# A change to a kernel

A Trainium2 kernel in raw Bass. Each change is traced through the code before it is run; then its result is given, and at the end why.

## The inputs

From the reference program:

~~~python
D_MODEL = 1024
BATCH = 1
SEQ = 512
DEPTH = 2
HEAD_DIM = 64
D_RNN = D_MODEL // 2
H_RNN = D_RNN // HEAD_DIM
RNN_BLOCK = D_RNN // H_RNN
CONV_W = 4
RG_C = 8.0
H_FOX = (D_MODEL // 2) // HEAD_DIM
FOX_W = H_FOX * HEAD_DIM
H_SB = D_MODEL // HEAD_DIM
SB_W = H_SB * HEAD_DIM
D_FF = 11 * D_MODEL // 4
Q_BLOCK = 128
RMS_EPS = 1e-6
N_EVEN = (DEPTH + 1) // 2
N_ODD = DEPTH // 2
HY_IN = 2 * D_RNN + 3 * FOX_W + H_FOX
HY_MIX = D_RNN + FOX_W
DEPTH_2 = 1
GRID_W = 64
CTX_LEN = 256
CHUNK = 128
RET_HEADS = 4
RET_DK = 128
RET_DV = 128
ML_HEADS = 4
ML_DH = 128
RET_W = RET_HEADS * RET_DK
RET_VW = RET_HEADS * RET_DV
ML_W = ML_HEADS * ML_DH
N_ML_GATES = 4 * ML_HEADS
FFN_HIDDEN = -((-8 * D_MODEL) // (3 * 256)) * 256
ROPE_BASE = 10000.0
EPS = 1e-6
IN_WIDTHS = (RET_W, RET_W, RET_VW, RET_VW, ML_W, ML_W, ML_W, ML_W, N_ML_GATES, D_MODEL, D_MODEL)
IN_COLS = sum(IN_WIDTHS)
_drawn_inputs = setup_inputs
def setup_inputs(seed=0):
    out = dict(first_inputs(seed))
    for name, value in second_inputs(seed + 1).items():
        if name != "x":
            out[name + "_2"] = value
    return out
def setup_inputs(seed=0):
    import zlib
    import numpy as np
    out = dict(_drawn_inputs(seed))
    spreads = {}
    factors = {'rg_gate_b': 8.0,
     'fox_qk_norm': 4.487,
     'b_ada_2': 2.796,
     'norm1_gain_2': 7.507,
     'norm2_gain_2': 8.0,
     'final_gain_2': 2.834}
    for name, (base, spread) in spreads.items():
        noise = np.random.default_rng([zlib.crc32(name.encode()), seed]).standard_normal(out[name].shape)
        drawn = base * np.exp(spread * noise) if base else spread * noise
        out[name] = __import__('jax').numpy.asarray(drawn.astype(out[name].dtype))
    for name, factor in factors.items():
        out[name] = (out[name] * factor).astype(out[name].dtype)
    return out
~~~

## The kernel

This version passes the check below. Parts that the changes do not touch are left out, as marked.

~~~python
from contextlib import ExitStack
import numpy as np
import concourse.bass as bass
from concourse import mybir
P = 128
D, S, SC = 1024, 512, 256
KT = D // P
FF = 2816
FT = FF // P
UNIT = 2048
UC = 256
FOXH, SBH, HD = 8, 16, 64
# ... lines 13 to 72 left out
V_CTX, V_RET, V_PREP, V_ML = 8, 15, 18, 21
# ... lines 74 to 86 left out
def build(nc, A):
    ctx = ExitStack()
    with ctx:
# ... lines 90 to 238 left out
                    sp.wait_ge(T["w_lo"].sem, 2 * i + s + 1)
                    load(s, 2 * i + s + 2)
            for k, unit in enumerate(HY_UNITS):
                sp.wait_ge(T["w_lo"].sem, U_HY + k - 1)
# ... lines 243 to 248 left out
                    sp.wait_ge(T["w_lo"].sem, 2 * i + (U_HYO + s - 1))
# ... lines 250 to 252 left out
                sp.wait_ge(T["w_lo"].sem, U_SB + before if before > 0 else U_SB - 1 + k)
# ... lines 254 to 258 left out
                sp.wait_ge(T["w_lo"].sem, U_SBO)
# ... lines 260 to 262 left out
                    sp.wait_ge(T["w_lo"].sem, 2 * i + (U_SBO + s + 1))
                    load((U_SBO + s) % 2, 2 * i + (U_SBO + s + 2))
            for k, unit in enumerate(B2_UNITS):
                sp.wait_ge(T["w_lo"].sem, U_B2 + k - 1)
# ... lines 267 to 270 left out
                    sp.wait_ge(T["w_lo"].sem, 2 * i + (u1 + s - 1))
# ... lines 272 to 321 left out
        def _(act):
# ... lines 323 to 471 left out
            def prepare(k):
                split(U_HY + k + 1)
# ... lines 474 to 653 left out
            def prepare(k):
                split(U_B2 + k + 1)
# ... lines 656 to 712 left out
            for k in range(V_RET):
# ... lines 714 to 719 left out
                if k == V_RET - 2:
                    decay(0)
            for h in range(NH):
                if h:
                    decay(h)
                    take(V_RET + h - 1)
                act.wait_ge(T["rt_st"].sem, h + 1)
                act.activation(rw["ST"][:, :, :].rearrange("p d v -> p (d v)"), PS[:, 2, 0:2 * P], ACT.Copy).then_inc(*T["rt_stc"].up())
                if h:
                    prepare(V_RET + h)
# ... lines 730 to 833 left out
        def _(dve):
            st, sm = T["dve_step"], T["small"]
            def split_lo(slot, u):
                dve.wait_ge(T["w_hi"].sem, u + 1)
                dve.tensor_tensor(WL[slot][:, :], RAW[slot][:, :], f32(WH[slot][:, :]), ALU.subtract).then_inc(*T["w_lo"].up())
# ... lines 839 to 1005 left out
                    dve.wait_ge(T["w_hi"].sem, 1)
                    dve.tensor_tensor(WL[0][:, 1024:2048], RAW[0][:, 1024:2048], f32(WH[0][:, 1024:2048]), ALU.subtract).then_inc(*T["w_lo"].up())
# ... lines 1008 to 1038 left out
            def prepare(k):
                split(U_HY + k + 1)
# ... lines 1041 to 1237 left out
                ahead = [U_SB + k for k in SB_AHEAD[q]]
                n = 3 * q + 3 if q + 1 < SBH // 2 else None
                sb_soft(2 * q, n)
                sb_soft(2 * q + 1)
                if q:
                    sb_low(q - 1)
                for u in ahead[:-1]:
                    split(u)
                if n:
                    take_step(n + 1)
                split(ahead[-1])
                if n:
                    take_step(n + 2)
            sb_low(SBH // 2 - 1)
            residual(RES["sb"], U_SBO, 1, False, 1.0, "ffn3", ahead=U_SBO + 1)
            def context_squares():
                step(dve.memset(SSC, 0.0))
                for t_ in range(KT):
                    dve.wait_ge(T["csq"].sem, t_ + 1)
                    dve.tensor_tensor(SSC, SSC, SQC(t_), ALU.add).then_inc(*T["css_acc"].up())
                    dve.wait_ge(*T["css_acc"].now())
            def context(c):
                def scaled(t_):
                    if t_ >= 2:
                        dve.wait_ge(T["ch_ready"].sem, t_ - 1)
                    dve.scalar_tensor_tensor(SQC(t_), b2["CT"][:, t_, :], CSC[:, 1, t_:t_ + 1], RINC, ALU.mult, ALU.mult).then_inc(*T["cht"].up())
                if c == 10:
                    dve.wait_ge(T["crms"].sem, 1)
                    dve.wait_ge(T["ss_acc"].sem, 8 * (RES["ffn3"] + 1) + 6)
                    scaled(0)
                    for t_ in range(KT):
                        if t_ + 1 < KT:
                            scaled(t_ + 1)
                        dve.wait_ge(T["chh"].sem, t_ + 1)
                        dve.scalar_tensor_tensor(hc["HCL"][:, t_, :], SQC(t_), MOD[:, t_, 1:2], f32(hc["HCH"][:, t_, :]), ALU.add,
                                                 ALU.subtract).then_inc(*T["ch_ready"].up())
            ffn(3, tail=context_squares, aside=context)
            def prepare(k):
                split(U_B2 + k + 1)
            prepare(0)
            MX, SM, KS = rw["MX"], rw["SM"], rw["KS"]
            def decay(h):
                if h == 0:
                    dve.wait_ge(T["const_in"].sem, 16 * 10)
                else:
                    dve.wait_ge(T["rt_sm"].sem, TB * h)
                step(dve.tensor_scalar(MX[:, :], rw["REL"][:, :], LGS[:, 12 + h:13 + h], None, ALU.mult))
                dve.scalar_tensor_tensor(MX[:, :], rw["REL"][:, :], LGS[:, h:h + 1], MX[:, :], ALU.mult, ALU.min).then_inc(*T["rt_e"].up())
            def decayed(h):
                dve.wait_ge(T["rt_x"].sem, h + 1)
                step(dve.tensor_tensor(MX[:, 384:512], MX[:, 384:512], IDENT[:, :], ALU.add))
                dve.wait_ge(T["rt_ce"].sem, h + 1)
                if h:
                    dve.wait_ge(T["rt_st"].sem, h)
                for k in range(4):
                    last = dve.tensor_scalar(KS[:, k, :], b2["CRK"][:, k % 2, P * h:P * h + P], TE[:, k:k + 1], None, ALU.mult)
                last.then_inc(*T["rt_ks"].up())
                for d_ in range(2):
                    dve.wait_ge(T["rt_qx"].sem, 2 * h + d_ + 1)
                    dve.tensor_tensor(rw["QF"][:, d_, :], rw["QF"][:, d_, :], b2["RQ"][:, h, :], ALU.mult).then_inc(*T["rt_q"].up())
            def kept_sums(h):
                dve.wait_ge(T["rt_sq"].sem, h + 1)
                dve.tensor_reduce(SUMS[:, 4 * h:4 * h + 4], SSACC[:, :].rearrange("p (t c) -> p t c", c=P), AX, ALU.add).then_inc(*T["rt_ss"].up())
            for k in range(V_RET):
                name, i = B2_VISITS[k][1]
                if k == 0:
                    normed = norm(N_NORM["norm1"], lambda kt: CSC[:, 0, kt:kt + 1], lambda kt: MOD[:, kt, 0:1])
                if name in ("rq", "rk"):
                    dve.wait_ge(T["const_in"].sem, 16 * 10)
                    for m in range(2):
                        q = b2[name.upper()][:, 2 * i + m, :]
                        if m == 0:
                            dve.wait_ge(T["rope_sw"].sem, T["rot_in"].n + 1)
                            T["rot_in"].n += 1
                        else:
                            dve.wait_ge(T["evac"].sem, ev(k))
                        step(dve.tensor_tensor(b2["SW"][:, 0, :], b2["SW"][:, 0, :], b2["ROPE"][:, 1, :], ALU.mult))
                        step(dve.tensor_tensor(q, q, b2["ROPE"][:, 0, :], ALU.mult))
                        dve.tensor_tensor(q, q, b2["SW"][:, 0, :], ALU.add).then_inc(*T["rope_done"].up())
                if k == V_RET - 2:
# ... lines 1318 to 1324 stand in the diff
                if h:
                    decay(h)
                    decayed(h)
                    kept_sums(h - 1)
                    dve.wait_ge(T["rt_o"].sem, h)
# ... lines 1330 to 1335 stand in the diff
            dve.wait_ge(T["rt_out"].sem, NH)
            dve.scalar_tensor_tensor(mw["AB"][0:36, :], FG[0:36, :], -1.0, FG[0:36, :], ALU.mult, ALU.max).then_inc(*T["ml_abs"].up())
            step(dve.memset(F[0:64, :], 0.0))
            step(dve.memset(GM[0:64, :], 0.0))
            step(dve.memset(ONE[0:36, :], 1.0))
            kept_sums(NH - 1)
            dve.wait_ge(T["ml_ln"].sem, 1)
            step(dve.scalar_tensor_tensor(FG[0:36, :], FG[0:36, :], 0.0, mw["AB"][0:36, :], ALU.min, ALU.subtract))
            def both_scans(dst, src, op):
                for rows, c, x, end in ((slice(0, 4), (lambda t: t[0:4, 0:SC]), (lambda t: t[0:4, SC:SC + S]), dst[0:4, SC - 1:SC]),
                                        (slice(32, 36), (lambda t: t[32:36, 0:SC][:, ::-1]), (lambda t: t[32:36, SC:SC + S][:, ::-1]), dst[32:36, 0:1])):
                    step(dve.tensor_tensor_scan(c(dst), ONE[rows, 0:SC], c(src), 0.0, ALU.mult, op))
                    step(dve.tensor_tensor_scan(x(dst), ONE[rows, 0:S], x(src), end, ALU.mult, op))
            both_scans(F, FG, ALU.add)
            step(dve.tensor_tensor(IG[0:36, :], IG[0:36, :], F[0:36, :], ALU.subtract))
            both_scans(GM, IG, ALU.max)
            dve.tensor_tensor(F[0:36, :], F[0:36, :], GM[0:36, :], ALU.add).then_inc(*T["ml_rows"].up())
            prepare(V_PREP + 1)
            dve.wait_ge(T["ml_bh"].sem, 1)
            dve.tensor_tensor(mx["GB"][64:128, 0:S], GM[0:64, SC:SC + S], f32(mx["GB"][0:64, 0:S]), ALU.subtract)
            dve.tensor_tensor(mx["GB"][64:128, S:S + 2], GM[0:64, 0:SC:SC - 1], f32(mx["GB"][0:64, S:S + 2]), ALU.subtract).then_inc(*T["ml_bl"].up())
            def ctx_keys(k):
                dve.wait_ge(T["ml_ws"].sem, k + 1)
                if k >= 2:
                    dve.wait_ge(T["ml_c0"].sem, k - 1)
                for c in range(2):
                    last = dve.tensor_scalar(mw["KS"][:, k % 2, c, :], b2["CMK"][:, c, P * (k // 2):P * (k // 2) + P], WS[:, k, c:c + 1], None, ALU.mult)
                last.then_inc(*T["ml_ks"].up())
            def own_keys(k):
                d_, r = k % 2, 32 * (k % 2) + k // 2
                dve.wait_ge(T["ml_off"].sem, k + 1)
                for j in range(TB):
                    t = slice(P * j, P * j + P)
                    last = dve.scalar_tensor_tensor(WM(k)[:, j, t], PS[:, gate_bank(k), t], mw["GCOL"][:, 2 + j, r:r + 1], mw["MSK"][:, d_, :],
                                                    ALU.add, ALU.add)
                last.then_inc(*T["ml_diag"].up())
            ctx_keys(0)
            ctx_keys(1)
            dve.wait_ge(T["const_in"].sem, 16 * 13)
            own_keys(0)
            prepare(V_PREP + 2)
            for k in range(2, 2 * NH):
                ctx_keys(k)
            prepare(V_PREP + 3)
            own_keys(1)
            def divided(h, d_):
                k, r = 2 * h + d_, 32 * d_ + h
                den, y = DEN[:, 4 * d_:4 * d_ + 4], heads_of(b2["MQ"], h)
                dve.wait_ge(T["ml_num"].sem, k + 1)
                step(dve.scalar_tensor_tensor(den, NUM[:, :, P], -1.0, mw["EXPM"][:, :, r], ALU.mult, ALU.max))
                step(dve.tensor_tensor(den, NUM[:, :, P], den, ALU.max))
                step(dve.reciprocal(den, den))
                for t in range(TB):
                    if d_ == 0:
                        last = dve.tensor_scalar(y[:, t, :], NUM[:, t, 0:P], den[:, t:t + 1], None, ALU.mult)
                    else:
                        if t == 0:
                            dve.wait_ge(T["ml_h"].sem, k)
                        last = dve.scalar_tensor_tensor(y[:, t, :], NUM[:, t, 0:P], den[:, t:t + 1], y[:, t, :], ALU.mult, ALU.add)
                last.then_inc(*T["ml_h"].up())
            def gated_out(h):
                dve.wait_ge(T["evac"].sem, ev(V_ML + h // 2))
                dve.wait_ge(T["ml_h"].sem, 2 * h + 2)
                y = heads_of(b2["MQ"], h)
                dve.tensor_tensor(y, y, mw["MO"][:, :, P * h:P * h + P], ALU.mult).then_inc(*T["hn_in"].up())
            def head_sums(h):
                dve.wait_ge(T["hn_sq"].sem, h + 1)
                dve.tensor_reduce(SUMS[:, 16 + 4 * h:20 + 4 * h], SSACC[:, :].rearrange("p (t c) -> p t c", c=P), AX, ALU.add)\
                    .then_inc(*T["hn_ss"].up())
            def inter(h, d_):
                dve.wait_ge(T["ml_w"].sem, 2 * h + d_ + 1)
                if h:
                    dve.wait_ge(T["ml_num"].sem, 2 * h + d_ - 1)
                dve.tensor_tensor(mw["QW"][:, d_, :], b2["MQ"][:, h, :], SQT[:, d_, :], ALU.mult).then_inc(*T["ml_qw"].up())
            def weighted(h, j):
                dve.wait_ge(T["ml_s"].sem, TB * h + j + 1)
                for d_ in range(2):
                    lo, hi = span(d_, j)
                    w = WM(2 * h + d_)
                    last = dve.tensor_tensor(w[:, j, lo:hi], PS[:, j % 2, lo:hi], w[:, j, lo:hi], ALU.mult)
# ... lines 1416 to 1500 left out
        def _(pe):
# ... lines 1502 to 1553 left out
                            pe.wait_ge(T["w_lo"].sem, 1)
# ... lines 1555 to 1558 left out
                        pe.wait_ge(T["w_lo"].sem, 2 * i + (u0 + s + 1))
# ... lines 1560 to 1578 left out
                        pe.wait_ge(T["w_lo"].sem, 2 * len(chunks) * i + (u + 1))
# ... lines 1580 to 1596 left out
                pe.wait_ge(T["w_lo"].sem, u + 1)
# ... lines 1598 to 1628 left out
                    pe.wait_ge(T["w_lo"].sem, u + 1)
# ... lines 1630 to 1726 left out
            pe.wait_ge(T["w_lo"].sem, U_HYO + 1)
# ... lines 1728 to 1741 left out
                    pe.wait_ge(T["w_lo"].sem, U_SB + k + 1)
# ... lines 1743 to 1795 left out
                    pe.wait_ge(T["w_lo"].sem, U_SBO + 1)
# ... lines 1797 to 1822 left out
            def visit(k):
# ... lines 1824 to 1828 left out
                elif 4 <= k < V_RET:
                    pe.wait_ge(T["evac"].sem, ev(k - 4))
                elif V_RET <= k < V_ML:
                    pe.wait_ge(T["evac"].sem, ev(k - 2))
                project(U_B2 + k, B2_VISITS[k][0], bank(k), 8 * N_NORM["norm1"] if k == V_CTX else None)
            for k in range(V_RET):
# ... lines 1835 to 1837 left out
            pe.wait_ge(T["evac"].sem, ev(V_RET - 2))
# ... lines 1839 to 1850 left out
            for h in range(NH):
                ret_scores(h, 0)
                ret_scores(h, 1)
                if h == 1:
                    pe.wait_ge(T["evac"].sem, ev(V_RET - 1))
                if h:
                    visit(V_RET + h - 1)
# ... lines 1858 to 1913 left out
                    pe.wait_ge(T["w_lo"].sem, u + 1)
# ... lines 1915 to 1962 left out
                pe.wait_ge(T["w_lo"].sem, u + 1)
# ... lines 1964 to 2114 left out
~~~

## The check

Each version is built for the chip and then run in the instruction-level simulator with its race detector on. The run must end, and the outputs must be finite and agree with the reference within bounds. A version can fail by a data race, a semaphore race, a deadlock, NaN or inf, wrong values, a read of memory that it has not written, or a refusal by the build. The simulator fills memory that was never written with NaN and refuses most reads of bytes that still belong to an earlier tile. The race detector takes semaphore waits and drains, with what follows from them, as order. Queue order serves between TensorE's matmuls and transposes, except in the row-tile case below; on another engine it does not order a compute instruction's write after an earlier compute instruction's read, whatever the distance. It also counts as data races, when nothing orders them, two engines on one PSUM bank and 32-partition quadrant, reads included; two matmuls from different row tiles of one tiling mode into one bank and quadrant; and two Pool instructions in which different Q7 cores both read or both write the same 16 partitions, the cores being counted from each operand's start partition. A wait on an engine's compute instruction covers its earlier compute instructions. Most reads of SBUF or PSUM bytes last written under another tensor's name are refused, padding included.

## Change 1, to the kernel above

~~~diff
--- before.py
+++ after.py
@@ -1318,7 +1318,8 @@
                     decay(0)
                 elif k == V_RET - 1:
                     decayed(0)
-                prepare(k + 1)
+                if k < V_RET - 1:
+                    prepare(k + 1)
                 if k < 4:
                     normed(2 * k, 2 * k + 2)
             for h in range(NH):
@@ -1330,6 +1331,8 @@
                 for j in range(TB):
                     dve.wait_ge(T["rt_s"].sem, TB * h + j + 1)
                     dve.tensor_tensor(SM[:, j, :], PS[:, j % 2, :], MX[:, 384 - P * j:896 - P * j], ALU.mult).then_inc(*T["rt_sm"].up())
+                    if h == 0 and j == 1:
+                        prepare(V_RET - 1)
                 if h:
                     prepare(V_RET + h)
             IG, FG, F, GM, ONE = gr["IG"], gr["FG"], mw["F"], mw["GM"], mw["ONE"]
~~~

### Trace

1. The hunks, in order.
 - Hunk 1 is in the vector queue's `for k in range(V_RET)` loop. `prepare(k + 1)` now runs only for k < V_RET - 1. It touches `RAW`, `WH`, `WL`, `w_hi` and `w_lo`.
 - Hunk 2 is in the `for h` loop. After the h = 0, j = 1 product from PSUM bank 1 into `SM`, a `prepare(V_RET - 1)` is added. It touches the same buffers and semaphores.

2. Which units were split before? `V_RET` is 15, and `prepare(k)` is `split(U_B2 + k + 1)`.
 - `prepare(0)` before the loop gives unit U_B2+1.
 - k = 0 gives U_B2+2, k = 7 gives U_B2+9, k = 13 calls `prepare(14)` for U_B2+15, and k = 14 calls `prepare(15)` for U_B2+16.
 - Then h = 1 calls `prepare(V_RET + h)` = `prepare(16)`, unit U_B2+17.
 - Each unit appears once.

3. Which units are split after? k = 13 still passes 13 < 14 and calls `prepare(14)`, unit U_B2+15. k = 14 is skipped. The added call at h = 0, j = 1 is `prepare(V_RET - 1)` = `prepare(14)`, unit U_B2+15 again. Then h = 1 gives U_B2+17. So U_B2+15 is split twice and U_B2+16 is never split here.

4. Does the count of `w_lo` fall short and hang a waiter? `split_lo` ends with one `.then_inc(*T["w_lo"].up())`. One call was removed and one added, so w_lo goes U_B2+16 after k = 13, U_B2+17 after the repeat, and U_B2+18 after h = 1. The totals match, so a hang is not forced. The repeat's own `dve.wait_ge(T["w_hi"].sem, u + 1)` asks for U_B2+16, which the first split of that unit already met. The body of `split` is left out, but its printed helper takes the slot and u.

5. May the memory loader overwrite `RAW` under the repeat?
 - The steady form is `sp.wait_ge(T["w_lo"].sem, 2 * i + s + 1)` then `load(s, 2 * i + s + 2)`: unit u waits for w_lo >= u - 1 and goes to the slot of u's parity.
 - The B2 form `U_B2 + k - 1` agrees. For k = 17 it waits for U_B2+16, which is reached at the first split of U_B2+15 (k = 13).
 - Unit U_B2+17 exists, since visits run past V_ML = 21, and it shares a slot with U_B2+15.
 - So from that point the DMA writes `RAW` of that slot.

6. Does anything order that DMA before or after the repeat's read `RAW[slot][:, :]`?
 - Before the repeat, the vector queue waits on `rt_s` >= 2 at h = 0, j = 1, and on signals of `decayed(0)`.
 - None of the printed waits concerns the load of U_B2+17. The ACT side reaches that unit only through its `prepare(V_RET + h)` at h = 1, after `rt_st` >= 2.
 - The repeat's `w_hi` threshold of U_B2+16 concerns the old unit only.
 - In the other direction, the loader's wait is satisfied by the first split, so it does not wait for the repeat.
 - A DMA write and a vector read of the same `RAW` bytes are therefore unordered. The Trainium skill's DMA page gives the completion semaphore as the ordering available, and none is waited on for this load.

7. The output of the repeat: it rewrites `WL` of unit U_B2+15, which PE needs for `visit(V_RET + h - 1)` = `visit(15)` at h = 1. PE's condition, w_lo >= U_B2+16 for that unit, was met by the first split, so that wait does not order the second write either. Whether `ret_scores(1, ...)` does is in omitted lines.

8. The missing unit: `visit(16)` projects U_B2+16 and needs w_lo >= U_B2+17, which the repeat supplies falsely. Its `WL` slot still holds the low part of U_B2+14. The loader may also start U_B2+18 on that count. The outcome is a wrong low-order correction, finite in size, whose effect on the outputs cannot be sized here.

9. The rest: skipping k = 14 leaves `decayed(0)` in place, and the added call sits after the `rt_sm` increment, so that product's signal is not delayed. The operands are of the same SBUF kind as every other split, so legality is unaffected.

10. Weighing: the index is off by one. The unordered `RAW` read against the load of U_B2+17 exists on every schedule, since it rests on missing semaphore order and not on timing. It is met before `visit(16)` uses the stale low part. The forecast is a data race, with wrong values as the runner-up.

Verdict before the run: it fails with a data race (chance of passing: 3 in 100).

### Result

The version failed with a data race.

~~~text
RaceCondition: Single-core race (core 0)
READ(sb_RAW0) without proper synchronization with prior op WRITE(sb_RAW0) that updates raw_loaded0 to 1456, but this READ only waited on raw_loaded0 >= 1440. The prior op is SDMA packets on HWDGE queue of SP (qSPDynamicHW) engines 0,1,2,3,4,5,6,7,8,9,10,11,12,13,14,15 (#200 on engine 0).
Prior Instruction I-236 :  SP DMACopy wait:S[w_lo]>=183 out=[dt.float32@sb_RAW0_set:[[2048, 128], [1, 2048]]] in=[dt.float32@in_weights_set+48496640:[[2048, 128], [1, 2048]]] queue=qSPDynamicHW mode=Copy oob_is_err=True cce_op=AluOpType.bypass single_packet=False ant_dge_precooked=True  update:S[raw_loaded0]+=16
Current Instruction I-4844 : DVE TensorTensor wait:S[w_hi]>=183 out=[dt.float32r@sb_WL0_set:[[2048, 128], [1, 2048]]] in=[dt.float32@sb_RAW0_set:[[2048, 128], [1, 2048]], dt.float32@sb_WH0_set:[[2048, 128], [1, 2048]]] op=AluOpType.subtract  update:S[w_lo]++1
~~~

## Trying a fix

Steps 3, 5 and 6 found it. The read of `sb_RAW0` in I-4844 is the repeated split (`w_hi` >= 183, so unit 182 = U_B2+15); I-236 reloads `RAW0` once `w_lo` >= 183, and the read covers only `raw_loaded0` >= 1440, not 1456. The moved call must name `prepare(V_RET)`.

~~~diff
--- before.py
+++ after.py
@@ -1333,5 +1333,5 @@
                     dve.tensor_tensor(SM[:, j, :], PS[:, j % 2, :], MX[:, 384 - P * j:896 - P * j], ALU.mult).then_inc(*T["rt_sm"].up())
                     if h == 0 and j == 1:
-                        prepare(V_RET - 1)
+                        prepare(V_RET)
                 if h:
                     prepare(V_RET + h)
~~~

`prepare(V_RET)` splits U_B2+16, the unit that the skipped k = 14 call handled, so every unit is split once, in order, and the loader's `w_lo` counts again mean the right slot is free. The new risk is a deadlock: the split now follows two `rt_s` waits. PE needs U_B2+16 only at `visit(16)`, in h = 2, and `visit(15)` uses the earlier unit, so no printed wait closes a cycle. The left-out lines leave a small doubt. Chance of passing: 93 in 100.

The patched version passed the check.

The patched version passed the check; it was not run on a chip. The patch cures the fault and keeps the whole change, since the last split of the loop still comes after the j = 1 product of h = 0, and gives up nothing. The forecast's small doubt about left-out lines did not come true in this run.

## Why change 1 failed

The rule comes from the code's own protocol: `w_lo` at u + 1 gives the slot of unit u back to the loader, so nothing may read that slot of `RAW` afterwards without waiting for the new load. Before the change each unit was split once and in order, which kept the count and the slot in step. A chip would be harmed: the low part may mix new `RAW` with old `WH`, and `visit(16)` lacks the low part of its unit whatever the timing (not run).

The trace in hindsight. The forecast was right. Steps 3, 5 and 6 decided it, and they hold.

Step 6's statement about the ACT queue leaned on partly omitted lines, and step 7 left the order against PE open; the result does not settle the latter. The second fault, U_B2+16 without its low part, follows from the code, though no run shows its effect. The patched version does not have it, since it splits that unit at h = 0, j = 1.

To carry over. When a call that splits a weight unit is moved between loops, list the unit numbers before and after: a unit repeated in place of another keeps the semaphore total right, but its split can read a slot already given back to the loader, and the other unit is left unsplit.
